# A change to a kernel

A Trainium2 kernel in Tile. Each change is traced through the code before it is run; then its result is given, and at the end why.

## The inputs

From the reference program:

~~~python
D_MODEL = 1024
BATCH = 1
SEQ = 512
DEPTH = 1
GRID_W = 64
CTX_LEN = 256
HEAD_DIM = 64
ATTN_Q_HEADS = 8
ATTN_KV_HEADS = 2
ATTN_GROUP = ATTN_Q_HEADS // ATTN_KV_HEADS
WINDOW = 128
ATTN_BLOCK = 128
ROPE_BASE = 10000.0
DN_HEADS = 8
DN_HEAD_DIM = 64
CONV_W = 3
CHUNK = 64
N_DIR = 2
D_FF = 4 * D_MODEL
EPS = 1e-6
NEG_INF = -1e30
ATTN_WIDTH = ATTN_Q_HEADS * HEAD_DIM
KV_WIDTH = ATTN_KV_HEADS * HEAD_DIM
DN_WIDTH = DN_HEADS * DN_HEAD_DIM
IN_SPLITS = (ATTN_WIDTH, KV_WIDTH, KV_WIDTH, DN_WIDTH, DN_WIDTH, DN_WIDTH, DN_WIDTH,
             N_DIR * DN_HEADS, N_DIR * DN_HEADS, D_MODEL, D_MODEL)
IN_WIDTH = 4 * DN_WIDTH + ATTN_WIDTH + 2 * KV_WIDTH + 2 * N_DIR * DN_HEADS + 2 * D_MODEL
kernel_name = "hybrid_swa_gdn_dit_layer"
_drawn_inputs = setup_inputs
def setup_inputs(seed: int = 0) -> dict:
    key = jax.random.key(seed)
    ks = jax.random.split(key, 24)
    f32 = jnp.float32
    nrm = lambda k, shape, s: jax.random.normal(k, shape, f32) * s
    dt = jnp.exp(jax.random.uniform(ks[12], (DEPTH, N_DIR, DN_HEADS), f32, np.log(1e-3), np.log(1e-1)))
    return {
        "x": nrm(ks[0], (BATCH, SEQ, D_MODEL), 1.0),
        "c": nrm(ks[1], (BATCH, D_MODEL), 1.0),
        "ctx": nrm(ks[2], (BATCH, CTX_LEN, D_MODEL), 1.0),
        "c_ctx": nrm(ks[3], (D_MODEL,), 1.0),
        "w_ada": nrm(ks[4], (DEPTH, D_MODEL, 6 * D_MODEL), 0.5 * D_MODEL ** -0.5),
        "b_ada": nrm(ks[5], (DEPTH, 6 * D_MODEL), 0.02),
        "g_norm1": 1.0 + nrm(ks[6], (DEPTH, D_MODEL), 0.1),
        "w_in": nrm(ks[7], (DEPTH, D_MODEL, IN_WIDTH), D_MODEL ** -0.5),
        "q_norm_g": 1.0 + nrm(ks[8], (DEPTH, HEAD_DIM), 0.1),
        "k_norm_g": 1.0 + nrm(ks[9], (DEPTH, HEAD_DIM), 0.1),
        "attn_sink": nrm(ks[10], (DEPTH, ATTN_Q_HEADS), 0.5),
        "conv_w": nrm(ks[11], (DEPTH, CONV_W, 3 * DN_WIDTH), CONV_W ** -0.5),
        "a_log": jnp.log(jax.random.uniform(ks[13], (DEPTH, N_DIR, DN_HEADS), f32, 1.0, 16.0)),
        "dt_bias": dt + jnp.log(-jnp.expm1(-dt)),
        "dn_norm_g": 1.0 + nrm(ks[14], (DEPTH, DN_HEAD_DIM), 0.1),
        "w_br_attn": nrm(ks[15], (DEPTH, ATTN_WIDTH, D_MODEL), ATTN_WIDTH ** -0.5),
        "w_br_dn": nrm(ks[16], (DEPTH, DN_WIDTH, D_MODEL), DN_WIDTH ** -0.5),
        "w_out": nrm(ks[17], (DEPTH, D_MODEL, D_MODEL), D_MODEL ** -0.5),
        "g_norm2": 1.0 + nrm(ks[18], (DEPTH, D_MODEL), 0.1),
        "w_mlp1": nrm(ks[19], (DEPTH, D_MODEL, D_FF), D_MODEL ** -0.5),
        "w_mlp2": nrm(ks[20], (DEPTH, D_FF, D_MODEL), D_FF ** -0.5),
    }
def setup_inputs(seed=0):
    import zlib
    import numpy as np
    out = dict(_drawn_inputs(seed))
    spreads = {}
    factors = {'ctx': 3.959,
     'g_norm1': 2.722,
     'q_norm_g': 8.0,
     'k_norm_g': 8.0,
     'attn_sink': 8.0,
     'dn_norm_g': 5.387}
    for name, (base, spread) in spreads.items():
        noise = np.random.default_rng([zlib.crc32(name.encode()), seed]).standard_normal(out[name].shape)
        drawn = base * np.exp(spread * noise) if base else spread * noise
        out[name] = __import__('jax').numpy.asarray(drawn.astype(out[name].dtype))
    for name, factor in factors.items():
        out[name] = (out[name] * factor).astype(out[name].dtype)
    return out
~~~

## The kernel

This version passes the check below.

~~~python
import numpy as np
from contextlib import ExitStack
import concourse.bass as bass
import concourse.tile as tile
from concourse import mybir
from concourse._compat import with_exitstack
F32 = mybir.dt.float32
F32R = mybir.dt.float32r
BF16 = mybir.dt.bfloat16
AF = mybir.ActivationFunctionType
ALU = mybir.AluOpType
AX = mybir.AxisListType
PSUM = bass.MemoryType.PSUM
NSLOT = 32
NWR, NWS, NPR = 4, 2, 5
P = 128
D = 1024
KT = D // P
SEQ = 512
CTX = 256
TOK = SEQ + CTX
HD = 64
NH = 8
CH = 32
NCC = CTX // CH
NCL = SEQ // CH
NC_ = NCC + NCL
WINDOW = 128
EPS = 1e-6
NEG = -1e30
SET_L, SET_E, SET_S = "natural_log_exp_and_others", "exp_and_others", "silu_and_others"
TABLES = {AF.Ln: [SET_L], AF.Exp: [SET_L, SET_E], AF.Tanh: [SET_E, SET_S], AF.Silu: [SET_S]}
T_AK, T_AV, T_AQ, T_AB = 0, 1, 2, 6
T_DK, T_DV, T_DQ, T_DZ = 7, 11, 15, 19
T_GA, T_GD = 23, 31
N_IN = 39
@with_exitstack
def tile_layer(ctx: ExitStack, tc: tile.TileContext, I: dict, out: bass.AP, dbg=None):
    nc = tc.nc
    V, A, G, PE = nc.vector, nc.scalar, nc.gpsimd, nc.tensor
    const = ctx.enter_context(tc.tile_pool(name="const", bufs=1))
    sb = ctx.enter_context(tc.tile_pool(name="sb", bufs=1))
    ps = ctx.enter_context(tc.tile_pool(name="ps", bufs=1, space=PSUM))
    dram = ctx.enter_context(tc.tile_pool(name="dram", bufs=1, space=bass.MemoryType.DRAM))
    uid = [0]
    def nm(s):
        uid[0] += 1
        return f"{s}_{uid[0]}"
    def slot(name="t"):
        return sb.tile([P, 1024], F32, tag="t", bufs=NSLOT, name=nm(name))
    def halves(name="t"):
        t = slot(name)
        return t[:, :512], t[:, 512:]
    def small(shape, name, dt=F32, bufs=4, tag=None):
        return sb.tile(shape, dt, tag=tag or name, bufs=bufs, name=nm(name))
    def xps(shape=(P, 512), name="x"):
        return ps.tile(list(shape), F32, tag="x", bufs=3, name=nm(name))
    turn = {"both": True, "n": 0}
    def gps(shape=(P, 512), name="g"):
        turn["n"] += 1
        if turn["both"] and turn["n"] % 2:
            return xps(shape, name)
        return ps.tile(list(shape), F32, tag="g", bufs=1, name=nm(name))
    def sps(name="s", tag="s"):
        return ps.tile([P, 2, 512], F32, tag=tag, bufs=1, name=nm(name))
    def cload(key, shape, dt=F32):
        t = const.tile(list(shape), F32, name=f"c_{key}")
        nc.sync.dma_start(out=t, in_=I[key])
        return t
    def dump(key, ap):
        if dbg is not None and key in dbg:
            nc.sync.dma_start(out=dbg[key], in_=ap)
    r32 = lambda ap: ap.bitcast(F32R)
    f32_ = lambda ap: ap.bitcast(F32)
    nosync = mybir.DependencyInfo(mybir.DependencyClass.NoSync, mybir.DependencyReason.DATA)
    actg = {"set": None, "head": None, "ops": []}
    def act(out_, in_, func, **kw):
        sets = TABLES.get(func)
        if sets and actg["set"] not in sets:
            head = A.preload_act_table_set(sets[0])
            for o in actg["ops"]:
                tc.add_manual_dep(head.ins, o.name, nosync, reason="table sets")
            actg.update(set=sets[0], head=head.ins, ops=[head.ins])
        r = A.activation(out_, in_, func, **kw)
        if sets:
            tc.add_manual_dep(r.ins, actg["head"].name, nosync, reason="table sets")
            actg["ops"].append(r.ins)
        return r
    cc = cload("cc", [P, KT, 2])
    xt = []
    for k2 in range(KT // 2):
        t = slot("x")
        nc.sync.dma_start(out=t, in_=I["xT"][k2])
        xt += [t[:, :512], t[:, 512:]]
    ct_ = []
    for k4 in range(KT // 4):
        t = slot("ctx")
        nc.sync.dma_start(out=t, in_=I["ctxT"][k4])
        ct_ += [t[:, i * 256:(i + 1) * 256] for i in range(4)]
    prm = cload("prm", [P, 188])
    ones = const.tile([P, P], F32, name="ones")
    V.memset(ones, 1.0)
    epsc = const.tile([P, 1], F32, name="epsc")
    V.memset(epsc, EPS)
    onec = const.tile([P, 1], F32, name="onec")
    V.memset(onec, 1.0)
    bada = prm[:, 0:48]
    g1 = prm[:, 48:56]
    g2 = prm[:, 56:64]
    qg = prm[:, 64:65]
    kg = prm[:, 65:66]
    gdn = prm[:, 66:67]
    sink = prm[:, 67:75]
    cw = prm[:, 75:111]
    alog = prm[:, 111:112]
    dtb = prm[:, 112:113]
    selq = prm[:, 113:145]
    scond = const.tile([P, KT, 2], F32, name="scond")
    act(scond, cc, AF.Silu)
    def sumsq(tiles, n, acc, sq):
        for i, t in enumerate(tiles):
            d = acc if i == 0 else sq[i % len(sq)]
            A.activation(d, t, AF.Square)
            if i:
                V.tensor_tensor(acc, acc, d, op=ALU.add)
    t, t_, t__ = slot("sq"), slot("sq"), slot("sq")
    sumsq(xt, SEQ, t[:, :512], [t_[:, :512], t_[:, 512:]])
    sumsq(ct_, CTX, t[:, 512:768], [t__[:, :256], t__[:, 256:512]])
    ssx = xps(name="ssx")
    PE.matmul(ssx, ones, t[:, :512], start=True, stop=True)
    ssc = xps((P, CTX), name="ssc")
    PE.matmul(ssc, ones, t[:, 512:768], start=True, stop=True)
    rx = const.tile([P, SEQ], F32, name="rx")
    rc = slot("rstd")[:, :CTX]
    act(rx, ssx, AF.Ln, bias=epsc, scale=1.0 / D)
    act(rc, ssc, AF.Ln, bias=epsc, scale=1.0 / D)
    act(rx, rx, AF.Exp, scale=-0.5)
    act(rc, rc, AF.Exp, scale=-0.5)
    def split(src, hi, lo, eng=None):
        A.activation(r32(hi), src, AF.Copy)
        (eng or V).tensor_tensor(r32(lo), src, hi, op=ALU.subtract)
    def wload(src, n=KT, pool=False):
        raw = sb.tile([P, KT, P], F32, tag="wr", bufs=NWR, name=nm("wr"))[:, :n]
        nc.sync.dma_start(out=raw, in_=src)
        if pool:
            hi, lo = (slot("w").rearrange("p (k c) -> p k c", k=KT) for _ in range(2))
        else:
            hi, lo = (sb.tile([P, KT, P], F32, tag=t, bufs=NWS, name=nm(t))[:, :n] for t in ("wh", "wl"))
        A.activation(r32(hi), raw, AF.Copy)
        V.tensor_tensor(r32(lo), raw, hi, op=ALU.subtract)
        return r32(hi), r32(lo)
    def mm3(acc, w, xs, start=True, stop=True, ks=None):
        ks = list(range(len(xs))) if ks is None else ks
        n = len(ks)
        for i, k in enumerate(ks):
            xhi, xlo = xs[i]
            PE.matmul(acc, w[0][:, k, :], xhi, start=(start and i == 0), stop=False)
            PE.matmul(acc, w[0][:, k, :], xlo, start=False, stop=False)
            PE.matmul(acc, w[1][:, k, :], xhi, start=False, stop=(stop and i == n - 1))
    c4 = const.tile([P, KT, 2, 2], F32, name="c4")
    split(scond, c4[:, :, :, 0], c4[:, :, :, 1])
    hx, hc = [], []
    early, EARLY = [], {0: T_AB, 2: T_DK}
    def modulate(kt, n, t, src, r, hi, lo):
        V.scalar_tensor_tensor(t, src, modA[:, kt, n:n + 1], r, op0=ALU.mult, op1=ALU.mult)
        A.activation(r32(hi), t, AF.Identity, bias=modS[:, kt, n:n + 1])
        V.scalar_tensor_tensor(r32(lo), t, modS[:, kt, n:n + 1], hi, op0=ALU.add, op1=ALU.subtract)
        return r32(hi), r32(lo)
    modA = const.tile([P, KT, 2], F32, name="modA")
    modS = const.tile([P, KT, 2], F32, name="modS")
    for kt in range(KT):
        rp = gps((4, 256), name="rp")
        for half in range(2):
            wa, whi, wlo = (sb.tile([P, 1024], F32, tag=t, bufs=b, name=nm(t)) for t, b in (("wr", NWR), ("wh", NWS), ("wl", NWS)))
            nc.sync.dma_start(out=wa, in_=I["wada1"][kt, half])
            split(wa, whi, wlo, G if half else V)
            for n, w in enumerate((whi, wlo)):
                for k in range(4):
                    PE.matmul(rp, r32(c4[:, half * 4 + k].rearrange("p w h -> p (w h)")), r32(w[:, k * 256:(k + 1) * 256]),
                              start=(half == n == k == 0), stop=(half == 1 and n == 1 and k == 3))
        t = slot("xn")
        row = t[0:4, 768:1024]
        V.tensor_copy(row, rp)
        mp = xps((P, 2, 2), name="mp")
        for half in range(2):
            PE.matmul(mp[:, half, :], row[:, half * P:(half + 1) * P], prm[0:4, 186:188], start=True, stop=True)
        V.tensor_scalar(modA[:, kt, :], mp[:, 0, :], bada[:, 8 + kt:9 + kt], 1.0, op0=ALU.add, op1=ALU.add)
        V.tensor_scalar(modA[:, kt, :], modA[:, kt, :], g1[:, kt:kt + 1], None, op0=ALU.mult)
        V.tensor_scalar(modS[:, kt, :], mp[:, 1, :], bada[:, kt:kt + 1], None, op0=ALU.add)
        xn, cn = t[:, :512], t[:, 512:768]
        hi, lo = halves("h")
        if kt % 2 == 0:
            hct = slot("hc")
        o = (kt % 2) * 256
        hcs = hct[:, o:o + 256], hct[:, 512 + o:768 + o]
        hx.append(modulate(kt, 0, xn, xt[kt], rx, hi, lo))
        hc.append(modulate(kt, 1, cn, ct_[kt], rc, *hcs))
        if kt in EARLY:
            early.append((wload(I["win"][EARLY[kt]], pool=True), sps("ge", "sz"[len(early)])))
        for (w, acc), k0 in zip(early, EARLY):
            for k in range(kt + 1) if kt == k0 else (kt,):
                mm3(acc[:, 0], w, [hx[k]], start=(k == 0), stop=(k == KT - 1), ks=[k])
                mm3(acc[:, 1, :CTX], w, [hc[k]], start=(k == 0), stop=(k == KT - 1), ks=[k])
        dump(f"h{kt}", hi)
    ident = cload("ident", [P, P])
    bones = cload("bones", [P, P])
    identb = const.tile([P, P], BF16, name="identb")
    V.tensor_copy(identb, ident)
    maskb = const.tile([P, 2, P], BF16, name="maskb")
    mt = slot("masks")
    nc.sync.dma_start(out=mt[:, :256], in_=I["masks"])
    V.tensor_copy(maskb, mt[:, :256].rearrange("p (d k) -> p d k", d=2))
    cost, sint = halves("cs")
    nc.sync.dma_start(out=cost, in_=I["cost"])
    nc.sync.dma_start(out=sint, in_=I["sint"])
    mi = cload("mi", [P, 2, CH])
    nmask = cload("nmask", [P, 2, CH])
    qmask = cload("qmask", [P, 4])
    def in_tile(ti, with_ctx):
        for (_, e), t in zip(early, EARLY.values()):
            if t == ti:
                return e[:, 0], e[:, 1, :CTX]
        w = wload(I["win"][ti])
        acc = gps(name="gl")
        mm3(acc, w, hx)
        if not with_ctx:
            return acc, None
        accc = xps((P, 256), name="gc")
        mm3(accc, w, hc)
        return acc, accc
    def half_slot(lst, i, name):
        if i % 2 == 0:
            lst.append(slot(name))
        return lst[-1][:, (i % 2) * 512:(i % 2) * 512 + 512]
    def qk_norm(acc, n, gain, scale):
        t = slot("raw")
        raw, sq = t[:, :n], t[:, 512:512 + n]
        rs = sq
        A.activation(sq, acc, AF.Square)
        V.tensor_scalar(raw, acc, gain, scale, op0=ALU.mult, op1=ALU.mult)
        ss = xps((P, n), name="ss")
        PE.matmul(ss, bones, sq, start=True, stop=True)
        act(rs, ss, AF.Ln, bias=epsc, scale=1.0 / HD)
        act(rs, rs, AF.Exp, scale=-0.5)
        V.tensor_tensor(raw, raw, rs, op=ALU.mult)
        return t
    def rope(t):
        qn, rot = t[:, :512], t[:, 512:]
        V.stream_shuffle(rot, qn, [(i + 16) % 32 for i in range(32)])
        G.tensor_tensor(qn, qn, cost, op=ALU.mult)
        V.tensor_tensor(rot, rot, sint, op=ALU.mult)
        V.tensor_tensor(qn, qn, rot, op=ALU.add)
        return qn
    def hilo(src, name="hl"):
        hi, lo = halves(name)
        split(src, hi, lo)
        return r32(hi), r32(lo)
    def attn_unit(qb, kv):
        rows = slice(64 * kv, 64 * kv + 64)
        b0, b1 = max(qb - 1, 0), min(qb + 1, 3)
        nb = b1 - b0 + 1
        nl = nb * P
        qs = slice(qb * P, (qb + 1) * P)
        ks = slice(b0 * P, (b1 + 1) * P)
        probs = []
        for j in range(4):
            h = kv * 4 + j
            s = sps()
            qhi, qlo = ql[j][0][rows, qs], ql[j][1][rows, qs]
            PE.matmul(s[:, 0, :nl], qhi, A_["kl"][0][rows, ks], start=True, stop=False)
            PE.matmul(s[:, 1, :CTX], qhi, A_["kc"][0][rows], start=True, stop=False)
            PE.matmul(s[:, 0, :nl], qhi, A_["kl"][1][rows, ks], start=False, stop=False)
            PE.matmul(s[:, 1, :CTX], qhi, A_["kc"][1][rows], start=False, stop=False)
            PE.matmul(s[:, 0, :nl], qlo, A_["kl"][0][rows, ks], start=False, stop=False)
            PE.matmul(s[:, 1, :CTX], qlo, A_["kc"][0][rows], start=False, stop=True)
            if qb > 0:
                PE.matmul(s[:, 0, :P], identb, maskb[:, 0, :], start=False, stop=(qb == 3))
            if qb < 3:
                PE.matmul(s[:, 0, nl - P:nl], identb, maskb[:, 1, :], start=False, stop=True)
            st = small([P, 8], "st")
            V.tensor_reduce(st[:, 0:1], s[:, 0, :nl], axis=AX.X, op=ALU.max)
            V.tensor_reduce(st[:, 1:2], s[:, 1, :CTX], axis=AX.X, op=ALU.max)
            V.tensor_tensor(st[:, 2:3], st[:, 0:1], st[:, 1:2], op=ALU.max)
            V.tensor_scalar(st[:, 3:4], st[:, 2:3], sink[:, h:h + 1], -1.0, op0=ALU.max, op1=ALU.mult)
            ng = st[:, 3:4]
            p = small([P, 640], "pr", bufs=NPR)
            act(p[:, CTX:CTX + nl], s[:, 0, :nl], AF.Exp, bias=ng, accum_out=st[:, 4:5])
            act(p[:, :CTX], s[:, 1, :CTX], AF.Exp, bias=ng, accum_out=st[:, 5:6])
            act(st[:, 6:7], sink[:, h:h + 1], AF.Exp, bias=ng)
            V.scalar_tensor_tensor(st[:, 7:8], st[:, 4:5], st[:, 5:6], st[:, 6:7], op0=ALU.add, op1=ALU.add)
            V.reciprocal(st[:, 7:8], st[:, 7:8])
            A.activation(p[:, :CTX + nl], p[:, :CTX + nl], AF.Copy, scale=st[:, 7:8])
            probs.append(p)
        pv = xps(name="pv")
        tiles = [(b * P, vt[4 + b]) for b in range(2)] + [(CTX + b * P, vt[b0 + b]) for b in range(nb)]
        for i, (off, (vhi, vlo)) in enumerate(tiles):
            pt = xps(name="pt")
            for j in range(4):
                PE.transpose(pt[:, j * P:(j + 1) * P], probs[j][:, off:off + P], ident)
            phi, plo = hilo(pt, "ph")
            PE.matmul(pv, vhi, phi, start=(i == 0), stop=False)
            PE.matmul(pv, vhi, plo, start=False, stop=False)
            PE.matmul(pv, vlo, phi, start=False, stop=(i == len(tiles) - 1))
        for j in range(4):
            split(pv[rows, j * P:(j + 1) * P], f32_(ql[j][0])[rows, qs], f32_(ql[j][1])[rows, qs])
    def conv(y, acc, n, ci):
        w = [cw[:, 3 * ci + j:3 * ci + j + 1] for j in range(3)]
        A.activation(y, acc, AF.Copy, scale=w[1])
        V.scalar_tensor_tensor(y[:, 1:], acc[:, :n - 1], w[0], y[:, 1:], op0=ALU.mult, op1=ALU.add)
        V.scalar_tensor_tensor(y[:, :n - 1], acc[:, 1:], w[2], y[:, :n - 1], op0=ALU.mult, op1=ALU.add)
    def l2n(y, scale, parts):
        n = parts[-1][1]
        t = slot("l2")
        A.activation(t[:, :n], y[:, :n], AF.Square)
        for lo, hi in parts:
            ss = xps((P, hi - lo), name="ss")
            PE.matmul(ss, bones, t[:, lo:hi], start=True, stop=True)
            act(t[:, lo:hi], ss, AF.Ln, bias=epsc)
        act(t[:, :n], t[:, :n], AF.Exp, scale=-0.5)
        if scale == 1.0:
            V.tensor_tensor(y[:, :n], y[:, :n], t[:, :n], op=ALU.mult)
        else:
            V.scalar_tensor_tensor(y[:, :n], y[:, :n], scale, t[:, :n], op0=ALU.mult, op1=ALU.mult)
    nega = const.tile([16, 1], F32, name="nega")
    act(nega, alog[0:16], AF.Exp)
    V.tensor_scalar(nega, nega, -1.0, None, op0=ALU.mult)
    gb = slot("gb")
    acc, accc = in_tile(T_AB, True)
    V.memset(gb[0:64, :TOK], 0.0)
    for src, o, n in ((acc, 0, SEQ), (accc, SEQ, CTX)):
        ad, mx = halves("ad")
        ad, mx = ad[0:16, :n], mx[0:16, :n]
        V.tensor_scalar(ad, src[0:16, :n], dtb[0:16], None, op0=ALU.add)
        V.tensor_scalar(mx, ad, 0.0, None, op0=ALU.max)
        A.activation(ad, ad, AF.Abs)
        act(ad, ad, AF.Exp, scale=-1.0)
        act(ad, ad, AF.Ln, bias=onec[0:16])
        V.tensor_tensor(mx, mx, ad, op=ALU.add)
        V.tensor_scalar(gb[0:16, o:o + n], mx, nega, None, op0=ALU.mult)
        be = gb[32:48, o:o + n]
        act(be, src[32:48, :n], AF.Exp, scale=-1.0)
        V.tensor_scalar(be, be, 1.0, None, op0=ALU.add)
        V.reciprocal(be, be)
    kT, vT = [], []
    def kv_tile(dst, ti, ci):
        acc, accc = in_tile(ti, True)
        t = slot("kv") if dst is vT else small([P, TOK], "kT")
        conv(t[:, :SEQ], acc, SEQ, ci)
        conv(t[:, SEQ:TOK], accc, CTX, ci)
        dst.append(t)
    for q in range(4):
        kv_tile(kT, T_DK + q, 4 + q)
    for q in range(4):
        act(kT[q][:, :TOK], kT[q][:, :TOK], AF.Silu)
    for q in range(4):
        l2n(kT[q], 1.0, ((0, SEQ), (SEQ, TOK)))
    def col(c):
        return SEQ + c * CH if c < NCC else (c - NCC) * CH
    def kch(q, c):
        return kT[q][:, col(c):col(c) + CH]
    def qch(q, c):
        return qT[q][:, col(c):col(c) + CH]
    def kt_ch(c, a):
        return KTt[c // 8][:, (c % 8) * P + a * HD:(c % 8) * P + (a + 1) * HD]
    def kt_ch2(c):
        return KTt[c // 8][:, (c % 8) * P:(c % 8 + 1) * P]
    def vt_ch(c):
        return VTt[c // 8][:, (c % 8) * P:(c % 8 + 1) * P]
    tri_ = slot("tri")[:, :512]
    nc.sync.dma_start(out=tri_, in_=I["tri"])
    tri = tri_.rearrange("p (n j) -> p n j", n=4)
    qsel_ = slot("qsel")[:, :512]
    nc.sync.dma_start(out=qsel_, in_=I["qsel"])
    qsel = qsel_.rearrange("p (n j) -> p n j", n=4)
    gp = xps((P, NC_, 2, 2, 2), name="gp")
    sel3 = selq.rearrange("p (q n) -> p q n", q=4)
    for c in range(NC_):
        for q in range(4):
            PE.matmul(gp[32 * q:32 * q + 32, c].rearrange("p x d a -> p (x d a)"), gb[0:64, col(c):col(c) + CH],
                      sel3[0:64, q, :], start=True, stop=True)
    gtok = const.tile([P, NC_, 2, 2], F32, name="gtok")
    btok = const.tile([P, NC_, 2, 2], F32, name="btok")
    V.tensor_copy(gtok, gp[:, :, 0])
    V.tensor_copy(btok, gp[:, :, 1])
    dump("gtok", gtok)
    eG = const.tile([P, NC_, 2, 2], F32, name="eG")
    tb = const.tile([P, NC_, 2, 2], F32, name="tb")
    egp = xps((P, 2, 2, NC_ * 2), name="egp")
    for d in range(2):
        gd_ = gtok[:, :, d, :]
        PE.matmul(egp[:, 0, d], tri[:, 2 + d, :], gd_, start=True, stop=True)
        PE.matmul(egp[:, 1, d], tri[:, d, :], gd_, start=True, stop=True)
    for d in range(2):
        act(eG[:, :, d, :], egp[:, 0, d].rearrange("p (c a) -> p c a", a=2), AF.Exp)
        act(tb[:, :, d, :], egp[:, 1, d].rearrange("p (c a) -> p c a", a=2), AF.Exp)
    V.tensor_tensor(tb, tb, btok, op=ALU.mult)
    tbq = const.tile([P, NC_ * 4, 4], F32, name="tbq")
    V.tensor_tensor(tbq, tb.rearrange("p c d a -> p (c d a)").unsqueeze(2).broadcast_to([P, NC_ * 4, 4]),
                    qmask.unsqueeze(1).broadcast_to([P, NC_ * 4, 4]), op=ALU.mult)
    egl = const.tile([P, 4, NC_, 2], F32, name="egl")
    glp = xps((P, 4, NC_, 2, 2), name="glp")
    for q in range(4):
        PE.matmul(glp[:, q].rearrange("p c d a -> p (c d a)"), qsel[:, q, :], gtok.rearrange("p c d a -> p (c d a)"),
                  start=True, stop=True)
    for a in range(2):
        act(egl[64 * a:64 * a + 64], glp[64 * a:64 * a + 64, :, :, :, a], AF.Exp)
    negA = [slot("nA") for _ in range(3)]
    qkn = [slot("qk") for _ in range(2)]
    v4 = lambda ap: ap.rearrange("p (c a i) -> p c a i", a=2, i=CH)
    for c8 in range(3):
        kk = sps("kk", "sz"[c8 % 2])
        for i in range(8):
            c = c8 * 8 + i
            for q in range(4):
                for a in range(2):
                    rows = slice(64 * a, 64 * a + 64)
                    PE.matmul(kk[32 * q:32 * q + 32, a, i * CH:(i + 1) * CH], kch(q, c)[rows], kch(q, c)[rows],
                              start=True, stop=True)
        for d in range(2):
            cs = slice(c8 * 8, c8 * 8 + 8)
            mg, mb = halves("mg")
            G.tensor_tensor(v4(mg), mi[:, d, :].unsqueeze(1).unsqueeze(1).broadcast_to([P, 8, 2, CH]),
                            gtok[:, cs, d, :].unsqueeze(3).broadcast_to([P, 8, 2, CH]), op=ALU.mult)
            G.tensor_tensor(v4(mb), nmask[:, d, :].unsqueeze(1).unsqueeze(1).broadcast_to([P, 8, 2, CH]),
                            btok[:, cs, d, :].unsqueeze(3).broadcast_to([P, 8, 2, CH]), op=ALU.mult)
            dp = xps(name="dp")
            PE.matmul(dp, tri[:, d, :], mg, start=True, stop=True)
            if c8 == 0:
                e, na, mo = slot("e")[:, :512], negA[0], d * 512
            else:
                mo = (c8 - 1) * 512
                e, na = qkn[d][:, mo:mo + 512], negA[1 + d]
            act(e, dp, AF.Exp)
            V.tensor_tensor(e, e, mb, op=ALU.mult)
            kkv = kk[:, :, 0:256].rearrange("p a (c i) -> p c a i", i=CH)
            V.tensor_tensor(v4(na[:, mo:mo + 512]), v4(e), kkv, op=ALU.mult)
    def fw(g, t):
        V.transpose(t.rearrange("p (i j) -> p i j", j=CH), negA[g].rearrange("p (m i) -> p i m", i=CH))
    def bw(g, t):
        V.transpose(t.rearrange("p (j i) -> p i j", i=CH), negA[g].rearrange("p (m i) -> p i m", i=CH))
    lowm = slot("lowm")
    nc.sync.dma_start(out=lowm, in_=I["lowm"])
    X = [slot("X") for _ in range(3)]
    X3 = [x.rearrange("p (r s) -> p r s", s=CH) for x in X]
    Xt_ = slot("Xt")
    Xt = [Xt_[:, i * 256:(i + 1) * 256] for i in range(4)]
    def invert(gs):
        for j in range(1, CH - 1):
            nr = CH - 1 - j
            tmp = [Xt[2 * g % 4 + j % 2] for g in gs]
            tv = [t[:, :nr * j].rearrange("p (r c) -> p r c", c=j) for t in tmp]
            for t, g in zip(tv, gs):
                V.tensor_tensor(t, X3[g][:, j + 1:, j:j + 1].broadcast_to([P, nr, j]),
                                X3[g][:, j:j + 1, 0:j].broadcast_to([P, nr, j]), op=ALU.mult)
            for t, g in zip(tv, gs):
                V.tensor_tensor(X3[g][:, j + 1:, 0:j], X3[g][:, j + 1:, 0:j], t, op=ALU.add)
            yield
        for g in gs:
            if g == 0:
                V.tensor_tensor(X[g], X[g], lowm, op=ALU.mult)
            V.memset(X[g][:, 0:CH * CH:CH + 1], 1.0)
        yield
    xc = {}
    def outT(g, key, fwd):
        xc[key] = dst = slot("xc")
        V.transpose(dst.rearrange("p (m i) -> p i m", i=CH), X3[g] if fwd else X3[g].rearrange("p r s -> p s r"))
    qT, qts = [], []
    szt, szs = [], []
    def q_tile(q):
        qT.append(half_slot(qts, q, "qT"))
        acc, _ = in_tile(T_DQ + q, False)
        conv(qT[q], acc, SEQ, q)
    def gate_tile(ti, t):
        acc, _ = in_tile(ti, False)
        act(t, acc, AF.Tanh, scale=0.5)
        return acc
    def z_tile(q):
        szt.append(half_slot(szs, q, "sz"))
        acc = gate_tile(T_DZ + q, szt[q])
        V.scalar_tensor_tensor(szt[q], szt[q], 1.0, acc, op0=ALU.add, op1=ALU.mult)
    ql, vt = [], []
    A_ = {}
    def k_attn():
        acc, accc = in_tile(T_AK, True)
        A_["kl"] = hilo(rope(qk_norm(acc, SEQ, kg, 1.0)), "kl")
        kvc = slot("kvc")
        split(qk_norm(accc, CTX, kg, 1.0)[:, :CTX], kvc[:, 0:256], kvc[:, 256:512])
        A_["kc"] = r32(kvc[:, 0:256]), r32(kvc[:, 256:512])
        A_["kvc"] = kvc
    def v_attn():
        acc, accc = in_tile(T_AV, True)
        kvc = A_["kvc"]
        raw = slot("vraw")
        A.activation(raw[:, :512], acc, AF.Copy)
        A.activation(raw[:, 512:768], accc, AF.Copy)
        pt = xps(name="vtp")
        for j in range(4):
            PE.transpose(pt[:, j * P:(j + 1) * P], raw[:, j * P:(j + 1) * P], ident)
        vl = hilo(pt, "vl")
        pt = xps((P, CTX), name="vtp")
        for j in range(2):
            PE.transpose(pt[:, j * P:(j + 1) * P], raw[:, 512 + j * P:512 + (j + 1) * P], ident)
        split(pt, kvc[:, 512:768], kvc[:, 768:1024])
        vt.extend(tuple(x[:, j * P:(j + 1) * P] for x in vl) for j in range(4))
        vt.extend((r32(kvc[:, 512 + j * P:512 + (j + 1) * P]), r32(kvc[:, 768 + j * P:768 + (j + 1) * P]))
                  for j in range(2))
    def q_attn(j):
        acc, _ = in_tile(T_AQ + j, False)
        ql.append(hilo(rope(qk_norm(acc, SEQ, qg, HD ** -0.5)), "ql"))
    def silu_v():
        for q in range(4):
            act(vT[q][:, :TOK], vT[q][:, :TOK], AF.Silu)
    def token_major(dst, src, grp):
        pt = xps(name="tp")
        o = col(grp * 4)
        for q in range(4):
            PE.transpose(pt[:, q * P:(q + 1) * P], src[q][:, o:o + P], ident)
        tm = slot("tm")[:, :512]
        A.activation(tm, pt, AF.Copy)
        hop = dram.tile([4, CH, 4, P], F32, tag="hop", bufs=4, name=nm("hop"))
        for j in range(4):
            nc.sync.dma_start(out=hop[:, :, j, :].rearrange("q t f -> t q f"),
                              in_=tm[32 * j:32 * j + 32].rearrange("t (q f) -> t q f", q=4))
        if grp // 2 not in dst:
            dst[grp // 2] = slot("KV")
        nc.sync.dma_start(out=dst[grp // 2][:, (grp % 2) * 512:(grp % 2) * 512 + 512],
                          in_=hop.rearrange("q t j f -> (q t) (j f)"))
    KTt, VTt = {}, {}
    def silu_q():
        for q in range(4):
            act(qT[q], qT[q], AF.Silu)
    def norm_q():
        for q in range(4):
            l2n(qT[q], HD ** -0.5, ((0, SEQ),))
    def qk_prod():
        for c8 in (1, 2):
            qk = sps("qk", "sz"[c8 % 2])
            for i in range(8):
                c = c8 * 8 + i
                for q in range(4):
                    for a in range(2):
                        rows = slice(64 * a, 64 * a + 64)
                        PE.matmul(qk[32 * q:32 * q + 32, a, i * CH:(i + 1) * CH], kch(q, c)[rows], qch(q, c)[rows],
                                  start=True, stop=True)
            qkv = qk[:, :, 0:256].rearrange("p a (c i) -> p c a i", i=CH)
            for d in range(2):
                e4 = v4(qkn[d][:, (c8 - 1) * 512:c8 * 512])
                V.tensor_tensor(e4, e4, qkv, op=ALU.mult)
    side = [lambda j=j: kv_tile(vT, T_DV + j, 8 + j) for j in range(4)] + [lambda j=j: q_tile(j) for j in range(4)]
    side += [silu_v, silu_q]
    for g in (4, 5, 0, 1, 2, 3):
        side += [lambda g=g: token_major(VTt, vT, g), lambda g=g: token_major(KTt, kT, g)]
    side += [norm_q, qk_prod, k_attn, v_attn] + [lambda j=j: q_attn(j) for j in range(4)]
    def run_side(n):
        for _ in range(n):
            if side:
                side.pop(0)()
    ots = [slot("ot") for _ in range(2)]
    ot = [ots[g // 2][:, (g % 2) * 512:(g % 2) * 512 + 512] for g in range(4)]
    def o_ch(c):
        c -= NCC
        return ot[c // 4][:, (c % 4) * P:(c % 4 + 1) * P]
    a2 = lambda ap: ap.rearrange("p (a v) -> p a v", a=2)
    state = [None, None]
    cut = lambda ts, n, w=1024: [t[:, i:i + n] for t in ts for i in range(0, w, n)]
    XBw, IBw, Sw, KXw = cut([slot("xb")], 256), cut([slot("ib")], 256), cut([slot("S")], 256), cut([slot("kx")], 512)
    def diag(eng, src, t):
        t = t.rearrange("p (a q i) -> p a q i", a=2, q=4)
        eng.tensor_tensor(t, a2(src).unsqueeze(2).broadcast_to([P, 2, 4, CH]),
                        qmask.unsqueeze(1).unsqueeze(3).broadcast_to([P, 2, 4, CH]), op=ALU.mult)
        return t.rearrange("p a q i -> p a (q i)")
    def chain_step(d, step):
        lat = step >= NCC
        if lat:
            c = step if d == 0 else NC_ - 1 - (step - NCC)
            src, mo = xc[1, d], (c - NCC) * 2 * CH
        else:
            c = step if d == 0 else NCC - 1 - step
            src, mo = xc[0, d], d * 512 + c * 2 * CH
        w = 2 * d + step % 2
        zt = sps("z", "z")
        xbt = diag(V, src[:, mo:mo + 2 * CH], XBw[w])
        if lat:
            ibt = diag(G, qkn[d][:, mo:mo + 2 * CH], IBw[w])
        S = state[d]
        last = step == NC_ - 1
        if not last:
            ktx = KXw[d].rearrange("p (a q f) -> p a q f", a=2, q=4)
            G.tensor_tensor(ktx, a2(kt_ch2(c)).unsqueeze(2).broadcast_to([P, 2, 4, HD]),
                            tbq[:, (c * 2 + d) * 2:(c * 2 + d) * 2 + 2, :].unsqueeze(3).broadcast_to([P, 2, 4, HD]),
                            op=ALU.mult)
        if S is not None:
            z = zt[:, :, 0:2 * HD]
            for src_ in (kch, qch) if lat else (kch,):
                o = HD if src_ is qch else 0
                for q in range(4):
                    for a in range(2):
                        rows = slice(64 * a, 64 * a + 64)
                        PE.matmul(z[32 * q:32 * q + 32, a, o:o + HD], src_(q, c)[rows], S[rows, q, :],
                                  start=True, stop=True)
            R = small([P, P], "R", bufs=3)
            for a in range(2):
                cs = slice(a * HD, a * HD + HD)
                V.scalar_tensor_tensor(R[:, cs], z[:, a, :HD], eG[:, c, d, a:a + 1], vt_ch(c)[:, cs],
                                       op0=ALU.mult, op1=ALU.subtract)
            if lat:
                zq = small([P, P], "zq", bufs=3)
                for a in (1, 0):
                    A.activation(zq[:, a * HD:(a + 1) * HD], z[:, a, HD:], AF.Copy, scale=eG[:, c, d, a:a + 1])
        else:
            R = vt_ch(c)
        u = zt[:, 1, 2 * HD:4 * HD]
        for a in range(2):
            PE.matmul(u[:, a * HD:(a + 1) * HD], xbt[:, a, :], R[:, a * HD:(a + 1) * HD], start=True, stop=True)
        us = small([P, P], "us", bufs=3)
        A.activation(us, u, AF.Copy)
        if not last:
            sn = xps((P, 256), name="sn")
            for q in range(4):
                for a in range(2):
                    PE.matmul(sn[64 * a:64 * a + 64, q * HD:(q + 1) * HD], ktx[:, a, q, :], us[:, a * HD:(a + 1) * HD],
                              start=True, stop=True)
            Sn = Sw[w].rearrange("p (q v) -> p q v", q=4)
            s3 = sn.rearrange("p (q v) -> p q v", q=4)
            if S is None:
                V.tensor_copy(Sn, s3)
            else:
                se = small([P, 4, HD], "se", bufs=2)
                G.tensor_tensor(se, S, egl[:, :, c, d].unsqueeze(2).broadcast_to([P, 4, HD]), op=ALU.mult)
                V.tensor_tensor(Sn, se, s3, op=ALU.subtract)
            state[d] = Sn
        if lat:
            oi = xps((P, P), name="oi")
            for a in range(2):
                PE.matmul(oi[:, a * HD:(a + 1) * HD], ibt[:, a, :], us[:, a * HD:(a + 1) * HD], start=True, stop=True)
            dst = o_ch(c)
            if step - NCC < NCL // 2:
                V.tensor_tensor(dst, zq, oi, op=ALU.add)
            else:
                V.tensor_tensor(zq, zq, oi, op=ALU.add)
                G.tensor_tensor(dst, dst, zq, op=ALU.add)
    fw(0, X[0])
    xb = slot("xb")
    bw(0, xb)
    V.tensor_tensor(X[0], X[0], xb, op=ALU.add)
    for n, _ in enumerate(invert([0])):
        if n % 3 == 2:
            run_side(1)
    run_side(12)
    outT(0, (0, 0), True)
    outT(0, (0, 1), False)
    G.tensor_copy(xc[0, 0][:, 512:], xc[0, 1][:, 512:])
    xc[0, 1] = xc[0, 0]
    fw(1, X[1])
    bw(2, X[2])
    turn["both"] = False
    step = 0
    for n, _ in enumerate(invert([1, 2])):
        if n % 4 == 3 and step < NCC:
            for d in range(2):
                chain_step(d, step)
            step += 1
        if n % 2 == 1:
            run_side(1)
    run_side(99)
    outT(1, (1, 0), True)
    outT(2, (1, 1), False)
    while step < NC_:
        for d in range(2):
            chain_step(d, step)
        step += 1
    for qb in range(4):
        for kv in range(2):
            attn_unit(qb, kv)
    xn_ = []
    for k2 in range(4):
        t = slot("xr")
        nc.sync.dma_start(out=t, in_=I["xT"][k2])
        xn_ += [t[:, :512], t[:, 512:]]
    hx.clear()
    for kt in range(KT):
        hx.append(modulate(kt, 0, small([P, 512], "gt", bufs=2), xn_[kt], rx, *halves("h")))
    modT = const.tile([P, 4, 8], F32, name="modT")
    def late_mod(grp):
        accm = slot("accm")
        for kt in range(KT):
            wa = sb.tile([P, KT, P], F32, tag="wr", bufs=NWR, name=nm("wa")).rearrange("p k c -> p (k c)")
            nc.sync.dma_start(out=wa, in_=I["wada2"][grp, kt])
            if kt == 0:
                V.tensor_scalar(accm, wa, scond[:, kt, 0:1], None, op0=ALU.mult)
            else:
                V.scalar_tensor_tensor(accm, wa, scond[:, kt, 0:1], accm, op0=ALU.mult, op1=ALU.add)
            yield
        mp = xps((P, 8), name="mpl")
        for j in range(8):
            PE.matmul(mp[:, j:j + 1], accm[:, j * P:(j + 1) * P], ones[:, 0:1], start=True, stop=True)
        V.tensor_tensor(modT[:, grp], mp, bada[:, 16 + 8 * grp:24 + 8 * grp], op=ALU.add)
    late = (x for grp in range(3) for x in late_mod(grp))
    gdt, gds = [], []
    def gate_a(ct):
        g = small([P, 512], "gt", bufs=2)
        gate_tile(T_GA + ct, g)
        V.scalar_tensor_tensor(gat[ct], g, 1.0, gat[ct], op0=ALU.add, op1=ALU.mult)
    def gate_d(ct):
        gdt.append(half_slot(gds, ct, "gd"))
        gate_tile(T_GD + ct, gdt[ct])
    gat, gas = [], []
    def br_a(ct):
        gat.append(half_slot(gas, ct, "ga"))
        w = wload(I["wbr"][0, ct], 4)
        pa = gps(name="pa")
        mm3(pa, w, ql)
        A.activation(gat[ct], pa, AF.Copy)
    for ct in range(8):
        br_a(ct)
    turn["both"] = True
    for q in range(4):
        z_tile(q)
    for ct in range(8):
        gate_a(ct)
        for _ in range(3):
            next(late, None)
    for _ in late:
        pass
    for ct in range(6):
        gate_d(ct)
    yd = [halves("yd") for _ in range(4)]
    gdnh = small([P, 1], "gdnh", bufs=1)
    V.tensor_scalar(gdnh, gdn, 0.5, None, op0=ALU.mult)
    for g in range(4):
        dump(f"o{g}", ot[g])
    hv = lambda ap: ap.rearrange("p (n v) -> p n v", v=HD)
    oss = small([P, 4, 8], "oss", bufs=1)
    for g in range(4):
        sq = slot("osq")[:, :512]
        A.activation(sq, ot[g], AF.Square)
        V.tensor_reduce(oss[:, g], hv(sq), axis=AX.X, op=ALU.add)
    act(oss, oss, AF.Ln, bias=epsc, scale=1.0 / HD)
    act(oss, oss, AF.Exp, scale=-0.5)
    for g in range(4):
        sq = slot("osq")[:, :512]
        V.tensor_tensor(hv(sq), hv(ot[g]), oss[:, g].unsqueeze(2).broadcast_to([P, 8, HD]), op=ALU.mult)
        pt = xps(name="otp")
        for j in range(4):
            PE.transpose(pt[:, j * P:(j + 1) * P], sq[:, j * P:(j + 1) * P], ident)
        p4 = pt.rearrange("p (c q t) -> p q c t", c=4, q=4)
        cs = slice(g * P, (g + 1) * P)
        t = slot("ydt")
        for q in range(4):
            yv = t[:, q * P:(q + 1) * P]
            V.scalar_tensor_tensor(yv.rearrange("p (c t) -> p c t", c=4), p4[:, q], gdnh,
                                   szt[q][:, cs].rearrange("p (c t) -> p c t", c=4), op0=ALU.mult, op1=ALU.mult)
            split(yv, yd[q][0][:, cs], yd[q][1][:, cs])
    dump("yd0", yd[0][0])
    for ct in range(6, 8):
        gate_d(ct)
    ys = []
    for ct in range(8):
        w = wload(I["wbr"][1, ct], 4)
        pd = gps(name="pd")
        mm3(pd, w, [(r32(a), r32(b)) for a, b in yd])
        V.scalar_tensor_tensor(gdt[ct], gdt[ct], 1.0, pd, op0=ALU.add, op1=ALU.mult)
        V.tensor_tensor(gdt[ct], gdt[ct], gat[ct], op=ALU.add)
        ys.append(hilo(gdt[ct], "y"))
    gt1h = small([P, 8], "gt1h", bufs=1)
    V.tensor_scalar(gt1h, modT[:, 0], 0.5, None, op0=ALU.mult)
    ssx = xps(name="ssx2")
    for ct in range(8):
        w = wload(I["wout"][ct])
        acc = gps(name="po")
        mm3(acc, w, ys)
        V.scalar_tensor_tensor(xn_[ct], acc, gt1h[:, ct:ct + 1], xn_[ct], op0=ALU.mult, op1=ALU.add)
        sq = slot("sq2")[:, :512]
        A.activation(sq, xn_[ct], AF.Square)
        PE.matmul(ssx, ones, sq, start=(ct == 0), stop=(ct == 7))
    dump("x10", xn_[0])
    rx = slot("rx2")[:, :512]
    act(rx, ssx, AF.Ln, bias=epsc, scale=1.0 / D)
    act(rx, rx, AF.Exp, scale=-0.5)
    mA = small([P, 8], "mA2", bufs=1)
    V.scalar_tensor_tensor(mA, modT[:, 2], 1.0, g2, op0=ALU.add, op1=ALU.mult)
    ms = []
    for kt in range(KT):
        xm = slot("xm")[:, :512]
        V.tensor_tensor(xm, xn_[kt], rx, op=ALU.mult)
        A.activation(xm, xm, AF.Identity, bias=modT[:, 1, kt:kt + 1], scale=mA[:, kt:kt + 1])
        ms.append(hilo(xm, "hm"))
    FT = 8
    for hf in range(4):
        act = []
        for f in range(FT):
            w = wload(I["wm1"][hf * FT + f])
            acc = gps(name="p1")
            mm3(acc, w, ms)
            t = slot("relu")
            r, r2 = t[:, :512], t[:, 512:]
            A.activation(r, acc, AF.Relu)
            V.tensor_tensor(r2, r, r, op=ALU.mult)
            act.append(hilo(r2, "act"))
        if hf == 0:
            for _ in late_mod(3):
                pass
        for ct in range(8):
            acc = gps(name="p2")
            w = wload(I["wm2"][ct * 4 + hf])
            mm3(acc, w, act)
            V.scalar_tensor_tensor(xn_[ct], acc, modT[:, 3, ct:ct + 1], xn_[ct], op0=ALU.mult, op1=ALU.add)
            if hf == 3:
                nc.sync.dma_start(out=out[ct], in_=xn_[ct])
def _constants():
    c = {}
    i = np.arange(P)
    c["ident"] = np.eye(P, dtype=np.float32)
    c["bones"] = (i[:, None] // 64 == i[None] // 64).astype(np.float32)
    m = np.zeros((P, 2, P), np.float32)
    m[:, 0] = np.where(i[None] >= i[:, None], 0.0, NEG)
    m[:, 1] = np.where(i[None] <= i[:, None], 0.0, NEG)
    c["masks"] = m.reshape(P, 256)
    nf = HD // 4
    fr = (np.float32(10000.0) ** (-np.arange(nf, dtype=np.float32) / np.float32(nf))).astype(np.float32)
    t = np.arange(SEQ)
    pos = np.stack([t // 64, t % 64]).astype(np.float32)
    f = np.arange(HD)
    ang = pos[f // 32][:, :] * fr[f % 16][:, None]
    sgn = np.where(f % 32 < 16, -1.0, 1.0)[:, None]
    c["cost"] = np.tile(np.cos(ang).astype(np.float32), (2, 1))
    c["sint"] = np.tile((np.sin(ang) * sgn).astype(np.float32), (2, 1))
    l, j = i[:, None], i[None]
    same = l // CH == j // CH
    tri = np.zeros((P, 4, P), np.float32)
    for n, cond in enumerate((l > j, l < j, l <= j, l >= j)):
        tri[:, n] = same & cond
    c["tri"] = tri.reshape(P, 512)
    l, j = (i % CH)[:, None], np.arange(CH)[None]
    c["mi"] = np.stack([l <= j, l >= j], 1).astype(np.float32)
    c["nmask"] = -np.stack([j >= l, j <= l], 1).astype(np.float32)
    qs = np.zeros((P, 4, P), np.float32)
    for q in range(4):
        qs[q * CH:(q + 1) * CH, q] = 1.0
    c["qsel"] = qs.reshape(P, 512)
    c["qmask"] = np.ascontiguousarray(qs[:, :, 0])
    r = np.arange(CH)
    c["lowm"] = np.tile((r[:, None] > r[None]).astype(np.float32).reshape(1, -1), (P, 1))
    return c
def pack(i):
    def blk(w):
        k, n = w.shape
        return np.ascontiguousarray(w.reshape(k // P, P, n // P, P).transpose(2, 1, 0, 3))
    cols = lambda v: v.reshape(-1, P).T
    a = {}
    x, c_, cx, cn = i["x"][0], i["c"][0], i["ctx"][0], i["c_ctx"]
    a["xT"] = np.ascontiguousarray(x.T.reshape(4, 2, P, SEQ).transpose(0, 2, 1, 3).reshape(4, P, 1024))
    a["ctxT"] = np.ascontiguousarray(cx.T.reshape(2, 4, P, CTX).transpose(0, 2, 1, 3).reshape(2, P, 1024))
    a["cc"] = np.ascontiguousarray(np.stack([cols(c_), cols(cn)], -1))
    wa = i["w_ada"][0]
    ka = wa.reshape(KT, P, 6, KT, P)
    w1 = np.stack([ka[:, :, 1], ka[:, :, 0]], 0).transpose(3, 1, 2, 0, 4)
    a["wada1"] = np.ascontiguousarray(w1.reshape(KT, 2, 4, P, 256).transpose(0, 1, 3, 2, 4).reshape(KT, 2, P, 1024))
    a["wada2"] = np.ascontiguousarray(ka[:, :, 2:].transpose(2, 0, 1, 3, 4).reshape(4, KT, P, 1024))
    w = i["w_in"][0]
    o = np.cumsum([0, 512, 128, 128, 512, 512, 512, 512, 16, 16, 1024, 1024])
    aq, ak, av, dq, dk, dv, dz, da, db, ga, gd = (w[:, o[n]:o[n + 1]] for n in range(11))
    aqp = aq.reshape(D, 2, 4, HD).transpose(0, 2, 1, 3).reshape(D, 512)
    z16 = np.zeros((D, 16), np.float32)
    ab = np.concatenate([da, z16, db, z16, np.zeros((D, 64), np.float32)], 1)
    a["win"] = blk(np.concatenate([ak, av, aqp, ab, dk, dv, dq, dz, ga, gd], 1))
    wba = i["w_br_attn"][0].reshape(2, 4, HD, D).transpose(1, 0, 2, 3).reshape(512, D)
    a["wbr"] = np.stack([blk(wba), blk(i["w_br_dn"][0])])
    a["wout"] = blk(i["w_out"][0])
    a["wm1"] = blk(i["w_mlp1"][0])
    m2 = i["w_mlp2"][0].reshape(4, 8, P, 8, P)
    a["wm2"] = np.ascontiguousarray(m2.transpose(3, 0, 2, 1, 4).reshape(32, P, KT, P))
    prm = np.zeros((P, 188), np.float32)
    prm[:, 0:48] = cols(i["b_ada"][0])
    prm[:, 48:56] = cols(i["g_norm1"][0])
    prm[:, 56:64] = cols(i["g_norm2"][0])
    prm[:, 64] = np.tile(i["q_norm_g"][0], 2)
    prm[:, 65] = np.tile(i["k_norm_g"][0], 2)
    prm[:, 66] = np.tile(i["dn_norm_g"][0], 2)
    prm[:, 67:75] = i["attn_sink"][0][None]
    prm[:, 75:111] = i["conv_w"][0].reshape(3, 12, P).transpose(2, 1, 0).reshape(P, 36)
    prm[0:16, 111] = i["a_log"][0].reshape(-1)
    prm[0:16, 112] = i["dt_bias"][0].reshape(-1)
    sel = np.zeros((64, 4, 2, 2, 2), np.float32)
    for q in range(4):
        for kind in range(2):
            for d in range(2):
                for h in range(2):
                    sel[kind * 32 + d * 8 + 2 * q + h, q, kind, d, h] = 1.0
    prm[0:64, 113:145] = sel.reshape(64, 32)
    prm[0:2, 186] = prm[2:4, 187] = 1.0
    a["prm"] = prm
    a.update(_constants())
    return a
def kernel(**inputs):
    import concourse.bacc as bacc
    from concourse.bass_utils import run_bass_kernel_spmd
    arrays = pack({k: np.asarray(v) for k, v in inputs.items()})
    nc = bacc.Bacc("TRN2", target_bir_lowering=False, num_devices=1)
    aps = {k: nc.dram_tensor(f"in_{k}", v.shape, mybir.dt.from_np(v.dtype), kind="ExternalInput").ap()
           for k, v in arrays.items()}
    out = nc.dram_tensor("out_0", (KT, P, SEQ), F32, kind="ExternalOutput").ap()
    with tile.TileContext(nc) as tc:
        tile_layer(tc, aps, out)
    r = run_bass_kernel_spmd(nc, [{f"in_{k}": v for k, v in arrays.items()}], core_ids=[0])
    o = r.results[0]["out_0"]
    return np.ascontiguousarray(o.reshape(D, SEQ).T)[None]
~~~

## The check

Each version is built for the chip and then run in the instruction-level simulator with its race detector on. The run must end, and the outputs must be finite and agree with the reference within bounds. A version can fail by a data race, a semaphore race, a deadlock, NaN or inf, wrong values, a read of memory that it has not written, or a refusal by the build. The simulator fills memory that was never written with NaN and refuses most reads of bytes that still belong to an earlier tile. Tile gives a tile its slot at its first write; tiles of one tag take their slots in the order in which the code first writes them, while other ready work may be reordered; a deadlock over slots is found when the kernel is built. The race detector takes semaphore waits and drains, with what follows from them, as order. Queue order serves between TensorE's matmuls and transposes, except in the row-tile case below; on another engine it does not order a compute instruction's write after an earlier compute instruction's read, whatever the distance. It also counts as data races, when nothing orders them, two engines on one PSUM bank and 32-partition quadrant, reads included; two matmuls from different row tiles of one tiling mode into one bank and quadrant; and two Pool instructions in which different Q7 cores both read or both write the same 16 partitions, the cores being counted from each operand's start partition. A wait on an engine's compute instruction covers its earlier compute instructions. Most reads of SBUF or PSUM bytes last written under another tensor's name are refused, padding included.

## Change 1, to the kernel above

~~~diff
--- before.py
+++ after.py
@@ -11,7 +11,7 @@
 ALU = mybir.AluOpType
 AX = mybir.AxisListType
 PSUM = bass.MemoryType.PSUM
-NSLOT = 32
+NSLOT = 30
 NWR, NWS, NPR = 4, 2, 5
 P = 128
 D = 1024
@@ -53,14 +53,12 @@
         return t[:, :512], t[:, 512:]
     def small(shape, name, dt=F32, bufs=4, tag=None):
         return sb.tile(shape, dt, tag=tag or name, bufs=bufs, name=nm(name))
-    def xps(shape=(P, 512), name="x"):
-        return ps.tile(list(shape), F32, tag="x", bufs=3, name=nm(name))
-    turn = {"both": True, "n": 0}
+    def xps(shape=(P, 512), name="x", tag="x"):
+        return ps.tile(list(shape), F32, tag=tag, bufs=2 if tag == "x" else 1, name=nm(name))
+    turn = [0]
     def gps(shape=(P, 512), name="g"):
-        turn["n"] += 1
-        if turn["both"] and turn["n"] % 2:
-            return xps(shape, name)
-        return ps.tile(list(shape), F32, tag="g", bufs=1, name=nm(name))
+        turn[0] += 1
+        return xps(shape, name, "gc"[turn[0] % 2])
     def sps(name="s", tag="s"):
         return ps.tile([P, 2, 512], F32, tag=tag, bufs=1, name=nm(name))
     def cload(key, shape, dt=F32):
@@ -225,7 +223,7 @@
         mm3(acc, w, hx)
         if not with_ctx:
             return acc, None
-        accc = xps((P, 256), name="gc")
+        accc = gps((P, 256), name="gc")
         mm3(accc, w, hc)
         return acc, accc
     def half_slot(lst, i, name):
@@ -297,7 +295,9 @@
             pt = xps(name="pt")
             for j in range(4):
                 PE.transpose(pt[:, j * P:(j + 1) * P], probs[j][:, off:off + P], ident)
-            phi, plo = hilo(pt, "ph")
+            ph = small([P, 1024], "ph", bufs=2)
+            split(pt, ph[:, :512], ph[:, 512:])
+            phi, plo = r32(ph[:, :512]), r32(ph[:, 512:])
             PE.matmul(pv, vhi, phi, start=(i == 0), stop=False)
             PE.matmul(pv, vhi, plo, start=False, stop=False)
             PE.matmul(pv, vlo, phi, start=False, stop=(i == len(tiles) - 1))
@@ -615,7 +615,7 @@
         us = small([P, P], "us", bufs=3)
         A.activation(us, u, AF.Copy)
         if not last:
-            sn = xps((P, 256), name="sn")
+            sn = xps((P, 256), "sn", "c")
             for q in range(4):
                 for a in range(2):
                     PE.matmul(sn[64 * a:64 * a + 64, q * HD:(q + 1) * HD], ktx[:, a, q, :], us[:, a * HD:(a + 1) * HD],
@@ -630,7 +630,7 @@
                 V.tensor_tensor(Sn, se, s3, op=ALU.subtract)
             state[d] = Sn
         if lat:
-            oi = xps((P, P), name="oi")
+            oi = xps((P, P), "oi", "g")
             for a in range(2):
                 PE.matmul(oi[:, a * HD:(a + 1) * HD], ibt[:, a, :], us[:, a * HD:(a + 1) * HD], start=True, stop=True)
             dst = o_ch(c)
@@ -653,7 +653,6 @@
     xc[0, 1] = xc[0, 0]
     fw(1, X[1])
     bw(2, X[2])
-    turn["both"] = False
     step = 0
     for n, _ in enumerate(invert([1, 2])):
         if n % 4 == 3 and step < NCC:
@@ -713,7 +712,6 @@
         A.activation(gat[ct], pa, AF.Copy)
     for ct in range(8):
         br_a(ct)
-    turn["both"] = True
     for q in range(4):
         z_tile(q)
     for ct in range(8):
~~~

### Trace

1. The hunks in order.
 - `NSLOT = 32` becomes 30: the SBUF tag "t" loses two slots of 4 KiB per partition.
 - `xps` gains a `tag` argument. Tag "x" drops from 3 banks to 2. Tag "c" is new, with 1 bank.
 - `gps` now always returns `"gc"[turn[0] % 2]`, so it alternates tags "c" and "g". The `both` switch is gone here and in two later hunks.
 - `in_tile`: `accc` moves from "x" to `gps`.
 - `attn_unit`: `phi, plo` move from "t" to a new SBUF tag "ph", `[P, 1024]`, bufs=2.
 - `chain_step`: `sn` goes to "c", `oi` to "g".

2. Space. PSUM before: x 3 + g 1 + s 2 + z 2 = 8 banks. After: x 2 + g 1 + c 1 + s 2 + z 2 = 8. Each "g" or "c" tile is at most 512 fp32, one bank. SBUF: 2 × 4 KiB leaves "t" and 2 × 4 KiB enters "ph", net zero. Both fit.

3. `ph` operands. `split(pt, ph[:, :512], ph[:, 512:])` has ScalarE write the high half and VectorE the low half, both before the three matmuls read them as `r32`. That is the old `hilo` on another tile. Both engines may read PSUM by the Trainium skill's PSUM page, and Tile orders their accesses to `pt`'s bank. Two buffers suffice because each pair dies after its three matmuls. This closes.

4. Tag "x" with two banks. In `attn_unit` the first writes run pt0, pv, pt1: pt0 takes one bank, pv the other, and pt1 reuses pt0's after the split. `ssx` and `ssc` use two, and both `Ln` reads precede the first `mp`. `ssx2` spans the `wout` loop with no second long-lived tile. `ss`, `tp`, `dp`, `gp`, `egp`, `glp` and `otp` live one at a time. This closes.

5. Tags "c" and "g" taken alone. One `in_tile(..., True)`, unless its tile is one of the `early` ones, makes two `gps` calls, so `acc` and `accc` land in different tags. The next such call repeats the same parity, since `sn` and `oi` do not touch `turn`. In program order each is consumed before the next tile of its tag, provided its consumers can write their SBUF outputs. Whether they can depends on the "t" slots.

6. "t" slots during the token-major group. `invert([0])` yields 31 times, and `n % 3 == 2` holds at n = 2, 5, ..., 29, which pops 10 side jobs. `run_side(12)` pops all twelve `token_major` calls. Live just before the first "KV" slot: `h` 8, `hc` 4, `cs` 1, `negA[1]` and `negA[2]` 2, `qkn` 2, `X[0]` 1, `Xt_` 1, `vT` 4, `qts` 2 = 25. `lowm` has been read for the last time. By K of group 2 there are five KV slots, total 30, and `tm` needs a 31st.
 Is this a deadlock? The last reader of `vT` is V of group 3, whose `PE.transpose` writes only a PSUM "x" tile. K2's `pt` holds one "x" bank and V3's `pt` can take the other, so those transposes can run ahead and release four slots. This closes, by ready work being reordered.

7. After that group. `outT` twice, the GpSimd copy, `fw(1, X[1])` and `bw(2, X[2])` leave: `h` 8, `hc` 4, `cs` 1, `qkn` 2, `Xt_` 1, `qts` 2, KV 6, `xc[0, 0]` 1, `X[1]` and `X[2]` 2 = 27. `X[0]`, `xc[0, 1]` and all `negA` are free. The peak on the way is 29.

8. `invert([1, 2])`. At n = 1 `norm_q` uses one transient slot. At n = 3 `chain_step` for step 0 first writes `xb`, `kx` and `S`, giving 30; then `qk_prod` runs, which takes no slot. At n = 5 `k_attn` runs:
 `A_["kl"] = hilo(rope(qk_norm(acc, SEQ, kg, 1.0)), "kl")`.
 `qk_norm` needs slot `raw`; `hilo` needs slot `kl` while `raw` is still its source; then `qk_norm(accc, ...)` needs a second `raw`, and `kvc` after it.

9. Can `raw` get a slot? `Xt_` is read and written only by the remaining VectorE steps of `invert`, which work inside `X` and `Xt` and need no new slot. They can run ahead and release it. Live is then 29, plus `raw` = 30. `acc` is read and its bank released.

10. Can `kl` get a slot? It would be the 31st of 30. Each other holder in turn:
 - `raw` is released only after the split into `kl`.
 - `hc` (4): last read by `mm3(accc, w, hc)` in `v_attn`. By step 5 that tile has the same tag as `k_attn`'s `accc`, one bank. `k_attn`'s `accc` is read only by `qk_norm(accc, ...)`, whose outputs go to the second `raw`, which follows `kl` in tag order. Blocked.
 - `h` and `cs`: last used in `q_attn`, behind the same banks and slots.
 - `KTt[0]`, `VTt[0]` and `xc[0, 0]`: need all eight context chain steps. If `accc` holds "c", step 1's `sn` is blocked at once. If `acc` held "c", step 1 can run, but step 2's `sn` follows `v_attn`'s `acc` in "c", and that waits for slot `vraw`, later than `kl`. Blocked.
 - `X[1]`, `X[2]`: released by `outT`, which writes new "xc" slots later in order.
 - `qkn`, `qts`, the other KV, `xb`, `kx`, `S`: last used in latent chain steps, which need `ib` and later slots.
 Nothing can release a slot, so this is a cycle.

11. Cross-check against 32 slots: 29 + `raw` + `kl` = 31; `raw` goes; second `raw` makes 31 and `kvc` 32. It fits exactly, and the old `accc` in "x" also left the `hc` readers free to run. So the count agrees with the constant of the passing code.

12. Remaining places. The attention section saves a slot through "ph", but that comes after the cycle. `sn` and `oi` keep their full-row matmuls, so no row-tile collision is added.

13. Weighing. Banks, bytes and operands close. The slot tag at `k_attn` needs 31 live tiles against 30, and the one early release (`hc`) is shut off by `accc` sharing the "c"/"g" banks. Tag order fixes this on every schedule, so the forecast is a slot deadlock found when the kernel is built. The remaining doubt is a miscount by one.

Verdict before the run: it deadlocks (chance of passing: 8 in 100).

### Result

The version deadlocked.

~~~text
DeadlockException: Deadlock detected!
Tile gc_307_2319 (needed by I-2320, InstMatmult from kernel.py::155) is waiting for a slot of tag 'g' of pool 'ps' (bufs=1); all of that tag's slots are held by gc_286_2169.
Tile wh_330_2484 (needed by I-2486, InstActivation from kernel.py::147) is waiting for a slot of tag 'wh' of pool 'sb' (bufs=2); all of that tag's slots are held by wh_304_2290, wh_313_2370.
Tile wr_823_5654 (needed by I-5655, InstDMACopy from kernel.py::142) is waiting for a slot of tag 'wr' of pool 'sb' (bufs=4); all of that tag's slots are held by wr_329_2482, wr_336_2536, wr_353_2650, wr_819_5634.
Tile kl_289_2206 (needed by I-2207, InstActivation from kernel.py::138) is waiting for a slot of tag 't' of pool 'sb' (bufs=30); all of that tag's slots are held by KV_225_1760, KV_229_1774, KV_239_1814, KV_243_1828, KV_253_1868, KV_257_1882, S_177_1281, X_170_1274, X_171_1275, cs_106_616, h_104_587, h_22_177, h_37_235, h_47_285, h_62_361, h_72_417, h_83_474, h_93_530, hc_23_178, hc_48_286, hc_73_418, hc_94_531, kx_178_1282, qT_204_1569, qT_213_1650, qk_149_1024, qk_150_1025, raw_287_2194, xb_175_1279, xc_264_1910.
Tile gl_315_2374 (needed by I-2375, InstMatmult from kernel.py::155) is waiting for a slot of tag 'c' of pool 'ps' (bufs=1); all of that tag's slots are held by gl_306_2294.
If the tiles on a line above must be live at the same time, raise bufs= for their tag or give some of them another tag.
  line 901, in kernel: with tile.TileContext(nc) as tc:
~~~

## Trying a fix

Step 10 found this: `kl_289` waits on tag "t", bufs=30, with `raw_287` among its thirty holders; `NSLOT = 30` set it off. Once `Xt_` is released, `kvc` makes 32. Dedicated "ph" occupies that space, so `ph` can borrow 4 KiB "wr" slots, keeping it off "t".

~~~diff
--- before.py
+++ after.py
@@ -12,5 +12,5 @@
 AX = mybir.AxisListType
 PSUM = bass.MemoryType.PSUM
-NSLOT = 30
+NSLOT = 32
 NWR, NWS, NPR = 4, 2, 5
 P = 128
@@ -296,5 +296,5 @@
             for j in range(4):
                 PE.transpose(pt[:, j * P:(j + 1) * P], probs[j][:, off:off + P], ident)
-            ph = small([P, 1024], "ph", bufs=2)
+            ph = small([P, 1024], "ph", bufs=NWR, tag="wr")
             split(pt, ph[:, :512], ph[:, 512:])
             phi, plo = r32(ph[:, :512]), r32(ph[:, 512:])
~~~

Once `Xt_` is released, 29 tiles plus `kl`, the second `raw` and `kvc` fill 32 slots; `v_attn` then releases four `hc`, and `q_attn(2)` peaks at 32 again. SBUF returns to the passing total. In code order one `ph` lives at a time, before the "wr" loads of `br_a`, and "c" and "g" never hold two live tiles. The remaining risk is a hidden PSUM fault or a miscount by one. Chance of passing: 88 in 100.

The patched version passed the check.

The run confirms that 32 "t" slots end the cycle with `accc` still in "c" and "g" (simulator only, not run on a chip). The patch cures the fault, but gives up the cut of "t" and the buffers that `ph` had alone: the later "wr" loads, from `br_a` on, queue behind every `ph`. Tags "wh" and "wl" have 4 KiB slots too and could carry the halves; that was not run.

## Why change 1 failed

Tag "t" has 30 slots, tiles of one tag are first written in code order, and a slot comes free only after the last use of its tile; the description of the check states the order, and the message lists the tiles that still hold the slots. The readers of `hc` sit in `v_attn`, behind a bank that `k_attn`'s `accc` keeps until the second `raw`, later than `kl` in tag order. In the passing kernel the 32 slots protected these lines.

On a chip. The build stops while the instructions are being ordered, so no program exists and nothing reaches a chip.

The trace in hindsight. Step 10 decided it, on the count of step 9, and the printed holders bear that count out. Step 10 left open whether `k_attn`'s `accc` held "c" or "g". The message settles it: "g" was the one, which is the branch where `sn` queues behind `v_attn`'s `acc`. Step 6's token-major peak is settled too, since all six KV tiles and both `X` tiles were placed. The patched version agrees with the slot count of step 11: 32 slots suffice, even with `accc` left in the "c" and "g" banks. Step 11 is wrong that the old `accc` in "x" also left the `hc` readers free to run: while `kl` waits, `v_attn`'s `accc` would queue in tag "x" behind the second `ss`, which reads the second `raw`, later than `kl` in tag order. So leaving `accc` in "x" would not have freed `hc` for `kl`.

To carry over. When a change cuts a shared slot tag, count the live tiles at each job that needs a new slot. Where the count exceeds the slots, check whether the readers that would release old slots can run first, with every slot and PSUM bank that they need and in the order of each tag.
